# Transformer block: two attention branches, then a 32-expert routed feed-forward layer

A Trainium2 kernel in Tile, and a series of changes to it. Each change is traced through the code, then its result is given.

The kernel normalises 256 tokens, runs a softmax attention branch and a gated linear attention branch, merges them, and forms a first residual in `zx` that is normalised into `x1`. A router then builds ranks and gates, and a loop over 32 experts gathers up to 64 tokens per expert, applies `up_proj`, `act_fn` and `down_proj`, and adds the scattered result into `x1` before the last normalisation. Most large weights stream on the SP queue through `Ring`, which hands a slot to the next wanted load when `done` returns it. In the expert loop PE multiplies into eight PSUM banks, ACT and DVE evacuate them, and small intermediates live in fixed column ranges given out by `part`. Semaphores generated from the tile accesses order the engines, and a runtime `If` handles experts that receive more than 64 tokens.

## The inputs

The reference program's inputs, by name, type and shape:

~~~text
x: float32 [1, 256, 1024]
c: float32 [1, 1024]
w_ada: float32 [1, 1024, 6144]
b_ada: float32 [1, 6144]
w_in: float32 [1, 1024, 6680]
fox_f_bias: float32 [1, 8]
w_gla_gate: float32 [1, 16, 512]
b_gla_gate: float32 [1, 512]
gla_norm_g: float32 [1, 1024]
w_branch_a: float32 [1, 512, 1024]
w_branch_b: float32 [1, 1024, 1024]
w_out: float32 [1, 1024, 1024]
ln1_g: float32 [1, 1024]
ln1_b: float32 [1, 1024]
w_router: float32 [1, 1024, 32]
b_router: float32 [1, 32]
w_up: float32 [1, 32, 1024, 2048]
b_up: float32 [1, 32, 2048]
w_down: float32 [1, 32, 1024, 1024]
b_down: float32 [1, 32, 1024]
ln2_g: float32 [1, 1024]
ln2_b: float32 [1, 1024]
~~~

## The kernel

This version passes the check below. Parts that the changes do not touch are left out, as marked.

~~~python
from collections import deque
from contextlib import ExitStack
import concourse.bass as bass
import concourse.tile as tile
from concourse import mybir
from concourse.bass import ds
from concourse._compat import with_exitstack
F32 = mybir.dt.float32
F32R = mybir.dt.float32r
I32 = mybir.dt.int32
AF = mybir.ActivationFunctionType
OP = mybir.AluOpType
AX = mybir.AxisListType
D = 1024
T = 256
KC = D // 128
E = 32
CAP = 64
EPS = 1e-5
ALPHA = 2.0 ** 0.25
NEG = -3.0e38
TAKEN = -3.3e38
FAR = 4096.0
LIMIT = 7.0
SWA = 1.702
LEVELS = (32, 16, 8, 4, 2, 1)
OFF = dict(fq=0, fk=512, fv=1024, ff=1536, gq=1544, gk=2056, gv=2568, gr=3592, glr=4616,
           ga=4632, gb=5656)
BLOCKS = [("fq", 0), ("fk", 0), ("fv", 0), ("gq", 0), ("gk", 0), ("gv", 0), ("gv", 1),
          ("ga", 0), ("ga", 1), ("gr", 0), ("gr", 1), ("gb", 0), ("gb", 1)]
EXPLN = "natural_log_exp_and_others"
FLAT = "p a b -> p (a b)"
def rows(ap, n, p=128):
    return bass.AP(tensor=ap.tensor, offset=ap.offset, ap=[[0, p], [1, n]])
class Ring:
    def __init__(self, queue):
        self.queue, self.free, self.todo, self.got, self.n = queue, deque(), deque(), {}, 0
    def add_slots(self, pool, tags):
        for t in tags:
            self.free.append((pool, t))
        self.pump()
    def want(self, src, a, b):
        self.todo.append((self.n, src, a, b))
        self.n += 1
        return self.n - 1
    def slot(self):
        pool, tag = self.free.popleft()
        return pool.tile([128, 2048], F32, tag=tag, bufs=1, name="w"), (pool, tag)
    def pump(self):
        while self.free and self.todo:
            i, src, a, b = self.todo.popleft()
            t, s = self.slot()
            v = t[:, :a * b].rearrange("p (a b) -> p a b", a=a)
            self.queue.dma_start(v, src)
            self.got[i] = (v, s)
    def __getitem__(self, i):
        return self.got[i][0]
    def done(self, i):
        self.free.append(self.got.pop(i)[1])
        self.pump()
class Bufs:
    def __init__(self, pool, tag, n, shape, dt=F32):
        self.pool, self.tag, self.shape, self.dt = pool, tag, shape, dt
        self.free, self.used = deque(range(n)), {}
    def now(self, shape=None, dt=None):
        i = self.free.popleft()
        t = self.pool.tile(shape or self.shape, dt or self.dt, tag=f"{self.tag}{i}", bufs=1, name=self.tag)
        self.used[id(t)] = (t, i)
        return t
    def get(self, shape=None, dt=None):
        while not self.free:
            yield
        return self.now(shape, dt)
    def put(self, *ts):
        for t in ts:
            self.free.append(self.used.pop(id(t))[1])
class Tasks:
    def __init__(self, width):
        self.width, self.run, self.wait, self.flags = width, [], deque(), set()
    def add(self, gen, *needs):
        self.wait.append((gen, needs))
    def tick(self):
        for g in list(self.run):
            if next(g, "end") == "end":
                self.run.remove(g)
        for item in list(self.wait):
            if len(self.run) >= self.width:
                break
            if all(n in self.flags for n in item[1]):
                self.wait.remove(item)
                self.run.append(item[0])
    def busy(self):
        return bool(self.run or self.wait)
@with_exitstack
def block_kernel(ctx, tc, x, c, w_ada, b_ada, w_in, fox_f_bias, w_gla_gate, b_gla_gate, gla_norm_g,
# ... lines 96 to 98 left out
    PE, DVE, ACT, POOL, SP = nc.tensor, nc.vector, nc.scalar, nc.gpsimd, nc.sync
    PSUM = bass.MemoryType.PSUM
    xf, outf = x[0], out[0]
    wada, wi = w_ada[0], w_in[0]
    def pool(stack, name, side, space=None):
        if space is not None:
            return stack.enter_context(tc.tile_pool(name=name, bufs=1, space=space))
        return stack.enter_context(tc.tile_pool(name=name, bufs=1, side=side, reuse_waits="tile"))
# ... lines 107 to 112 left out
    ctx.enter_context(tc.manual_schedule())
    ring = Ring(SP)
    hold = {}
    side = Tasks(WIDTH)
# ... lines 117 to 124 left out
    ptb = Bufs(mx, "pT", 2, bank)
    def v2(t):
        return t.rearrange("p (a b) -> p a b", a=2)
    def three(out_, lhs, rhs, start, stop):
        (lh, ll), (rh, rl) = lhs, rhs
        PE.matmul(out_, lh, rh, start=start, stop=False, skip_group_check=True)
        PE.matmul(out_, lh, rl, start=False, stop=False, skip_group_check=True)
        PE.matmul(out_, ll, rh, start=False, stop=stop, skip_group_check=True)
    ACT.preload_act_table_set(EXPLN)
    ring.free.extend((per, f"r{i}") for i in range(RA))
    smallv = per.tile([32, 128], F32, name="smallv")
    SP.dma_start(smallv[0:8, :], c.rearrange("o (k p) -> (o k) p", p=128))
    xn = []
    for tb in range(2):
        t = gle.now()
        SP.dma_start(t, xf[tb * 128:(tb + 1) * 128, :])
        xn.append(t)
    ACT.dma_start(smallv[8:16, :], gla_norm_g.rearrange("o (k p) -> (o k) p", p=128))
    ACT.dma_start(smallv[16:32, :], b_ada[:, 0:2048].rearrange("o (k p) -> (o k) p", p=128))
    for k in range(KC):
        ring.want(wada[k * 128:(k + 1) * 128, 0:2048].rearrange("p (a b) -> p a b", a=4), 4, 512)
    def half_loads(src, nk, c0):
        return [ring.want(src[i * 512:(i + 1) * 512, c0:c0 + 512].rearrange("(k p) n -> p k n", p=128), 4, 512)
                for i in range(nk // 4)]
    slots = []
    for name, i in BLOCKS:
        for r in half_loads(wi, KC, OFF[name] + 512 * i):
            slots += [(r, 0), (r, 1)]
    for w, nk in ((w_branch_a, 4), (w_branch_b, 8), (w_out, 8)):
        for n in range(2):
            for r in half_loads(w[0], nk, n * 512):
                slots += [(r, 0), (r, 1)]
    up_i, down_i = {}, {}
    def want_up(e):
        up_i[e] = [ring.want(w_up[0, e, k * 128:(k + 1) * 128, :].rearrange("p (a b) -> p a b", a=4), 4, 512)
                   for k in range(KC)]
    def want_down(e):
        down_i[e] = [ring.want(w_down[0, e, i * 256:(i + 1) * 256, :].rearrange("(k p) n -> p k n", p=128), 2, D)
                     for i in range(4)]
    want_up(0)
    for e in range(E):
        if e + 1 < E:
            want_up(e + 1)
        want_down(e)
    ring.pump()
    fbias = mx.tile([128, 8], F32, name="fbias")
    wgg = ptb.now([17, 512])
    wr = per.tile([128, KC, E], F32, name="wr")
    br = per.tile([1, E], F32, name="br")
    bupT = per.tile([128, 16, E], F32, name="bupT")
    def small_loads():
        wfg = hold["wfg"] = sl.now([128, KC, 24])
        SP.dma_start(wfg[:, :, 0:8], wi[:, OFF["ff"]:OFF["ff"] + 8].rearrange("(k p) n -> p k n", p=128))
        SP.dma_start(wfg[:, :, 8:24], wi[:, OFF["glr"]:OFF["glr"] + 16].rearrange("(k p) n -> p k n", p=128))
        SP.dma_start(fbias, rows(fox_f_bias, 8))
        SP.dma_start(wgg[0:16], w_gla_gate[0])
        SP.dma_start(wgg[16:17], b_gla_gate)
    def tmp128(dt=F32):
        return sl.now([128, 128], dt)
    jp = tmp128(I32)
    POOL.iota(jp, pattern=[[1, 128]], base=0, channel_multiplier=-1)
    pi = tmp128(I32)
    POOL.iota(pi, pattern=[[0, 128]], base=0, channel_multiplier=1)
    ji = tmp128(I32)
    POOL.iota(ji, pattern=[[1, 128]], base=0, channel_multiplier=0)
    ident = per.tile([128, 128], F32, name="ident")
    DVE.tensor_scalar(ident, jp, 0.0, None, op0=OP.is_equal)
    eps_t = per.tile([128, 1], F32, name="eps_t")
    DVE.memset(eps_t, EPS)
    one_t = per.tile([128, 1], F32, name="one_t")
    DVE.memset(one_t, 1.0)
    sgc = mx.tile([16, 128], F32, name="sgc")
    ACT.activation(sgc[0:8], smallv[0:8], AF.Exp, scale=-1.0)
    DVE.tensor_scalar(sgc[0:8], sgc[0:8], 1.0, None, op0=OP.add)
    DVE.reciprocal(sgc[0:8], sgc[0:8])
    DVE.tensor_tensor(smallv[0:8], smallv[0:8], sgc[0:8], op=OP.mult)
    p = tr.now()
    PE.transpose(p[:, 0:32], smallv, ident[0:32, 0:32])
    cols = per.tile([128, 32], F32, name="cols")
# ... lines 204 to 209 left out
    def bn_half(st, i, src):
        DVE.bn_stats(st[:, i, :], src)
    def bn_tile():
        return per.tile([128, 2, 6], F32, tag="bn", bufs=2, name="bn")
    def moments(st):
        mv = per.tile([128, 4], F32, tag="mv", bufs=4, name="mv")
        DVE.bn_aggr(mv[:, 0:2], st.rearrange(FLAT))
        ACT.activation(mv[:, 3:4], mv[:, 1:2], AF.Ln, bias=eps_t)
        ACT.activation(mv[:, 2:3], mv[:, 3:4], AF.Exp, scale=-0.5)
        return mv
    def stats(src):
        st = bn_tile()
        for i in range(2):
            bn_half(st, i, src[:, i * 512:(i + 1) * 512])
        return moments(st)
    nT = [gst.now([128, 4, T]) for _ in range(2)]
    for tb in range(2):
        mv = stats(xn[tb])
        DVE.tensor_scalar(xn[tb], xn[tb], mv[:, 0:1], mv[:, 2:3], op0=OP.subtract, op1=OP.mult)
        for hf in range(2):
# ... lines 230 to 234 left out
            if hf:
                DVE.tensor_copy(d, s)
            else:
                ACT.activation(d, s, AF.Copy)
            tr.put(p)
# ... lines 240 to 242 left out
    strict = per.tile([128, 128], F32, name="strict")
    DVE.tensor_scalar(strict, jp, 0.0, None, op0=OP.is_gt)
    ones = per.tile([128, 128], F32, name="ones")
    DVE.memset(ones, 1.0)
    onesr = per.tile([128, 128], F32R, name="onesr")
    DVE.tensor_copy(onesr, ones)
    trior = mx.tile([128, 256], F32R, name="trior")
# ... lines 250 to 256 left out
    tri64 = mx.tile([128, 128], F32, name="tri64")
# ... lines 258 to 262 left out
    for L in LEVELS:
        m = mx.tile([128, 64], F32, name=f"lv{L}")
# ... lines 265 to 267 left out
        a = mx.tile([128, 64], F32, name="lvt", tag="lvt", bufs=2)
# ... lines 269 to 273 left out
    for k in range(KC):
        for j in range(4):
            PE.matmul(p[32 * j:32 * j + 32, :], csrep[:, k, :], ring[k][:, j, :],
                      start=(k == 0), stop=(k == KC - 1))
        ring.done(k)
        if k == 4:
            small_loads()
# ... lines 281 to 287 left out
    shc = mx.tile([128, 16], F32, name="shc")
# ... lines 289 to 293 left out
    uh = per.tile([128, KC, T], F32R, name="uh", tag="U1")
    ul = per.tile([128, KC, T], F32R, name="ul", tag="U2")
    def u_sub(k):
        DVE.tensor_tensor(ul[:, k, :], nT[k // 4][:, k % 4, :], uh[:, k, :], op=OP.subtract)
# ... lines 298 to 310 left out
    def used(s):
        whb.put(parts[s][2])
        wlb.put(parts[s][3])
        del parts[s]
    def prep(s):
        if s >= len(slots) or s in parts:
            return
        r, hf = slots[s]
        src = ring[r].rearrange(FLAT)[:, hf * 1024:(hf + 1) * 1024]
        wh, wl = whb.now(), wlb.now()
        ACT.activation(wh, src, AF.Copy)
        if s % 3 == 2 and s < 52:
            POOL.tensor_tensor(wl, src, wh, op=OP.subtract)
        else:
            DVE.tensor_tensor(wl, src, wh, op=OP.subtract)
        parts[s] = (v2(wh), v2(wl), wh, wl)
        if hf:
            ring.done(r)
    modrow = gp.tile([128, 2, 512], F32, name="modrow")
    def ada(q):
        a_ = per.tile([128, D], F32, tag="acc", bufs=1, name="acc")
        POOL.memset(a_, 0.0)
        SP.dma_start(a_[0:1], b_ada[:, q * D:(q + 1) * D])
        w = {}
        def ld(k):
            w[k] = adb.now()
            SP.dma_start(w[k], wada[k * 128:(k + 1) * 128, q * D:(q + 1) * D])
# ... lines 338 to 356 left out
    def all_ada():
# ... lines 358 to 368 left out
        yield
        DVE.tensor_copy(bupT, p.rearrange("p (a b) -> p a b", a=16))
        tr.put(p)
        adb.put(*t)
    lsg = mx.tile([128, 2, 8], F32, name="lsg")
    lsgh = mx.tile([128, 2, 8], F32R, name="lsgh")
    lsgl = mx.tile([128, 2, 8], F32R, name="lsgl")
    cum = mx.tile([128, 2, 8], F32, name="cum")
    nb = mx.tile([128, 8, T], F32, name="nb", tag="nbgr", bufs=1)
    bT = mx.tile([128, 4, T], F32, name="bT")
    bf = bT.rearrange("p h t -> p (h t)")
    def ff_mm():
        wfh, wfl = hold["wf"]
        pf = mm.now()
        for tb in range(2):
            for k in range(KC):
                s = slice(tb * 128, (tb + 1) * 128)
                three(pf[:, tb * 24:(tb + 1) * 24], (uh[:, k, s], ul[:, k, s]), (wfh[:, k, :], wfl[:, k, :]),
                      k == 0, k == KC - 1)
        return pf
    def log_sig(dst, src, tmp):
        ACT.activation(tmp, src, AF.Abs)
        ACT.activation(tmp, tmp, AF.Exp, scale=-1.0)
        ACT.activation(tmp, tmp, AF.Ln, bias=one_t)
        return lambda: DVE.scalar_tensor_tensor(dst, src, 0.0, tmp, op0=OP.min, op1=OP.subtract)
    def gates_task(pf):
        pf3 = pf[:, 0:48].rearrange("p (a b) -> p a b", a=2)
        fx = mx.tile([128, 2, 8], F32, name="fx")
        glr = mx.tile([128, 2, 16], F32, name="glr")
# ... lines 398 to 404 left out
        fa = mx.tile([128, 2, 8], F32, name="fa")
        fin = log_sig(lsg.rearrange(FLAT), fx.rearrange(FLAT), fa.rearrange(FLAT))
        yield
        glrT = mx.tile([17, T], F32, name="glrT")
# ... lines 409 to 456 left out
        def spread(h):
            r = []
            for t in (lsgh, lsgl):
                b = yield from sl.get([128, 2, 128], F32R)
                DVE.tensor_copy(b, t[:, :, h:h + 1].to_broadcast([128, 2, 128]))
                r.append(b)
            return r
# ... lines 464 to 483 left out
    gqk = gp.tile([128, 8, T], F32, name="gqk", tag="q8b", bufs=1)
    gq, gk = gqk[:, 0:4, :], gqk[:, 4:8, :]
    qf, kf = gq.rearrange("p h t -> p (h t)"), gk.rearrange("p h t -> p (h t)")
    gv = mx.tile([128, 2, D], F32, name="gv")
    acc = mx.tile([128, 2, 4, 128], F32, name="acc")
    kdT = mx.tile([128, 2, 4, 128], F32, name="kdT")
    ebl = mx.tile([128, 4, 4], F32, name="ebl")
# ... lines 491 to 505 left out
    def level_task(L):
        n = 1024 // (2 * L)
        def v(t):
            return t.rearrange("p (n two l) -> p n two l", two=2, l=L)
# ... lines 510 to 519 left out
        ke = yield from glk.get([128, 4, T])
        POOL.tensor_tensor(ke.rearrange("p h t -> p (h t)"), kf, e, op=OP.mult)
        DVE.tensor_tensor(qe.rearrange("p h a t -> p (h a t)").rearrange("p (n l) -> p n l", l=L),
                          v(qf)[:, :, 1, :], e4[:, :, 1, :], op=OP.mult)
# ... lines 524 to 542 left out
    def kd_task():
# ... lines 544 to 550 left out
        kd = yield from glk.get([128, 4, T])
        POOL.tensor_tensor(kd.rearrange("p h t -> p (h t)"), kf, ed, op=OP.mult)
        gle.put(ed)
        yield
# ... lines 555 to 566 left out
    def gla_scores():
# ... lines 568 to 580 left out
        yield
        POOL.tensor_tensor(qf, qf, eb, op=OP.mult)
        gle.put(eb)
        side.flags.add("scores")
        yield
    S = [None]
    def states_task():
        for n in range(3):
            S.append((yield from gst.get([128, 4, 256])))
        for n in range(3):
# ... lines 591 to 600 left out
            for h in range(4):
                p = ps[h // 2][:, (h % 2) * 256:(h % 2 + 1) * 256]
                if n == 0:
                    DVE.tensor_copy(S[1][:, h, :], p)
                else:
                    DVE.scalar_tensor_tensor(S[n + 1][:, h, :], S[n][:, h, :], ebl[:, h, n:n + 1], p,
                                             op0=OP.mult, op1=OP.add)
# ... lines 608 to 611 left out
    def gla_out(h):
        if h == 0:
            ybn["t"] = mx.tile([128, 8, T], F32, name="ybn", tag="nbgr", bufs=1)
# ... lines 615 to 645 left out
    def gla_outs():
        pend, todo = [], deque(range(4))
        t = 0
        while todo or pend:
            if todo and len(pend) < 2 and t % 2 == 0:
                pend.append(gla_out(todo.popleft()))
            for g in list(pend):
                if next(g, "end") == "end":
                    pend.remove(g)
            t += 1
            yield
        side.flags.add("gla")
    fqk = gp.tile([128, 8, T], F32, name="fqk", tag="q8a", bufs=1)
    fq, fk = fqk[:, 0:4, :], fqk[:, 4:8, :]
    fv = mx.tile([128, 2, 512], F32, name="fv")
    yah = gp.tile([128, 4, T], F32R, name="yah", tag="yah", bufs=1)
    yal = gp.tile([128, 4, T], F32R, name="yal", tag="yal", bufs=1)
    def fox(hp):
# ... lines 664 to 676 left out
        sm = mx.tile([128, 3, 4], F32, tag="sm", bufs=3, name="sm")
        for a, tb, n, su in units:
            DVE.scalar_tensor_tensor(su[:, 0:n], ss[a][:, tb * 128:tb * 128 + n],
                                     cum[:, tb, hp * 2 + a:hp * 2 + a + 1], nb[:, hp * 2 + a, 0:n],
                                     op0=OP.add, op1=OP.add)
            POOL.affine_select(su[:, n - 128:n], su[:, n - 128:n], pattern=[[-1, 128]],
                               compare_op=OP.is_ge, fill=NEG, base=0, channel_multiplier=1)
        sc.put(*ss)
# ... lines 685 to 706 left out
        for a in range(2):
            pT = yield from ptb.get([128, 384])
            if a:
                ACT.activation(pT, ps[a][:, 0:384], AF.Copy)
            else:
                DVE.tensor_copy(pT, ps[a][:, 0:384])
            pts.append(pT)
# ... lines 714 to 716 left out
        for sb in range(2):
            for a in range(2):
                h = hp * 2 + a
                PE.matmul(pya[a * 64:a * 64 + 64, sb * 128:T], fv[:, sb, h * 64:(h + 1) * 64],
                          pts[a][:, 256:384] if sb else pts[a][:, 0:256],
                          start=(sb == 0), stop=(sb == 1))
        ptb.put(*pts)
# ... lines 724 to 728 left out
    def fox_all():
        pend, todo = [], deque(range(4))
        t = 0
        while todo or pend:
            if todo and len(pend) < 3 and t % 4 == 0:
                pend.append(fox(todo.popleft()))
            for g in list(pend):
                if next(g, "end") == "end":
                    pend.remove(g)
            t += 1
            yield
        side.flags.add("fox")
    ybh = gp.tile([128, 8, T], F32R, name="ybh")
    ybl = gp.tile([128, 8, T], F32R, name="ybl")
    def u_of(k):
        return uh[:, k, :], ul[:, k, :]
    def mm_T(ps, part, k0, rhs, nk):
        wh, wl = part[:2]
        for kk in range(2):
            if kk:
                side.tick()
            k = k0 + kk
            for cb in range(4):
                cs = slice(cb * 128, (cb + 1) * 128)
                three(ps[cb // 2][:, (cb % 2) * T:(cb % 2 + 1) * T], (wh[:, kk, cs], wl[:, kk, cs]), rhs(k),
                      k == 0 and cb % 2 == 0, k == nk - 1)
    def mm_N(ps, part, k0, lhs, nk, tbs=(0, 1)):
        wh, wl = part[:2]
        for tb in tbs:
            if tb and len(tbs) > 1:
                side.tick()
            for kk in range(2):
                k = k0 + kk
                three(ps[tb], lhs(k, slice(tb * 128, (tb + 1) * 128)), (wh[:, kk, :], wl[:, kk, :]),
                      k == 0, k == nk - 1)
    def evac2(dsts, ps, scale):
        if scale is None:
            ACT.activation(dsts[0], ps[0], AF.Copy)
            DVE.tensor_copy(dsts[1], ps[1])
        else:
            ACT.activation(dsts[0], ps[0], AF.Copy, scale=scale)
            DVE.tensor_scalar(dsts[1], ps[1], scale, None, op0=OP.mult)
    def need(flag):
        while flag not in side.flags:
            side.tick()
    def finish(name, i, ps):
# ... lines 775 to 783 left out
        elif name in ("ga", "gb"):
            if i == 0:
                need("fox" if name == "ga" else "gla")
                hold[name] = gp.tile([128, 8, T], F32, name=name, tag=dict(ga="q8a", gb="q8b")[name], bufs=1)
            t = hold[name]
            evac2([t[:, 4 * i:4 * i + 2, :], t[:, 4 * i + 2:4 * i + 4, :]], [v2(p) for p in ps], None)
        else:
            side.add(gr_task(i, ps), "gla")
        if name != "gr":
# ... lines 793 to 813 left out
    def sig_task():
        for t in (hold["ga"], hold["gb"]):
            for i in range(4):
                ACT.activation(t[:, 2 * i:2 * i + 2, :], t[:, 2 * i:2 * i + 2, :], AF.Sigmoid)
                if i % 2:
                    yield
        side.flags.add("sig")
    LA = 2
# ... lines 822 to 830 left out
    for s in range(52):
# ... lines 832 to 837 left out
            while len(mm.free) < 2:
                side.tick()
            ps = [mm.now(), mm.now()]
        if name in ("fv", "gv"):
            mm_N(ps, parts[s], (s % 4) * 2, lambda k, t: (uh[:, k, t], ul[:, k, t]), KC)
        else:
            mm_T(ps, parts[s], (s % 4) * 2, u_of, KC)
        used(s)
        if s % 4 == 3:
            prev = (name, i, ps)
        if s == 1:
            wfg = hold["wfg"]
            wfh, wfl = hold["wf"] = [sl.now([128, KC, 24], F32R) for _ in range(2)]
            ACT.activation(wfh, wfg, AF.Copy)
            DVE.tensor_tensor(wfl, wfg, wfh, op=OP.subtract)
        if s == 3:
            pf = ff_mm()
            sl.put(hold["wfg"], *hold["wf"])
            side.run.append(gates_task(pf))
            hold["g"] = 0
        side.tick()
    finish(*prev)
    side.add(sig_task(), "gla")
    for f in ("ada5", "yb1", "sig"):
        need(f)
    st_m.close()
    late = pool(ctx, "late", "right")
    rB = pool(ctx, "ringB", "right")
    ring.add_slots(rB, [f"b{i}" for i in range(RB)])
    zx = []
    for tb in range(2):
        t = late.tile([128, D], F32, name=f"z{tb}")
        SP.dma_start(t, xf[tb * 128:(tb + 1) * 128, :])
        zx.append(t)
    ln1gb = per.tile([128, 2 * D], F32, name="ln1gb", tag="U2")
    SP.dma_start(ln1gb[:, 0:D], rows(ln1_g, D))
    SP.dma_start(ln1gb[:, D:2 * D], rows(ln1_b, D))
    SP.dma_start(wr, w_router[0].rearrange("(k p) n -> p k n", p=128))
    SP.dma_start(br, b_router)
    lnrow = late.tile([128, 512], F32, name="lnrow")
    for j in range(4):
        SP.dma_start(lnrow[32 * j:32 * j + 1], (ln2_g if j < 2 else ln2_b)[:, (j % 2) * 512:(j % 2 + 1) * 512])
    mh = late.tile([128, 8, T], F32R, name="mh", tag="M1")
    ml = late.tile([128, 8, T], F32R, name="ml", tag="M2")
    g1row = per.tile([128, D], F32, name="g1row", tag="acc", bufs=1)
    mod2 = per.tile([128, 2 * D], F32, name="mod2", tag="U1")
    g2s = late.tile([128, 512], F32, name="g2s")
    bdg = late.tile([E, D], F32, name="bdg")
    def rows_task():
        mr = [gp.tile([128, 2, 512], F32R, name="mr", tag=t, bufs=1) for t in ("yah", "yal")]
        ACT.activation(mr[0], modrow, AF.Copy)
        DVE.tensor_tensor(mr[1], modrow, mr[0], op=OP.subtract)
        SP.dma_start(bdg, b_down[0])
        yield
        dst = [g1row[:, 0:512], g1row[:, 512:1024], mod2[:, 0:512], mod2[:, 512:1024], mod2[:, 1024:1536],
               mod2[:, 1536:2048]]
        for i in range(8):
            g, j = divmod(i, 4)
            p = yield from sc.get()
            for q in range(2):
                PE.matmul(p, onesr[32 * j:32 * j + 1, :], mr[q][32 * j:32 * j + 1, g, :],
                          start=(q == 0), stop=(q == 1))
            yield
            if i in (0, 1, 4, 5):
                DVE.tensor_scalar(dst[i], p, 1.0, None, op0=OP.add)
            elif i in (2, 3):
                ACT.activation(dst[i], p, AF.Copy)
            else:
                r = slice((i - 6) * 64, (i - 6) * 64 + 64)
                DVE.tensor_scalar(g2s[r], p[r], 1.0, None, op0=OP.add)
# ... lines 908 to 912 left out
    def gate_mul(t, n, ps):
        for q in range(2):
            s = slice(n * 4 + q * 2, n * 4 + q * 2 + 2)
            DVE.tensor_tensor(t[:, s, :], t[:, s, :], v2(ps[q]), op=OP.mult)
    def merge(n):
        for q in range(2):
            s = slice(n * 4 + q * 2, n * 4 + q * 2 + 2)
            a, b = hold["ga"][:, s, :], hold["gb"][:, s, :]
            DVE.tensor_tensor(b, b, a, op=OP.add)
            ACT.activation(mh[:, s, :], b, AF.Copy)
            DVE.tensor_tensor(ml[:, s, :], b, mh[:, s, :], op=OP.subtract)
    prev = None
    for s in range(52, 64):
# ... lines 926 to 929 left out
        a = s < 56
        i = s - 52 if a else s - 56
        nk = 4 if a else 8
        per_b = nk // 2
        n, k0 = i // per_b, (i % per_b) * 2
        if k0 == 0:
            ps = [mm.now(), mm.now()]
        if a:
            mm_T(ps, parts[s], k0, lambda k: (yah[:, k, :], yal[:, k, :]), nk)
        else:
            mm_T(ps, parts[s], k0, lambda k: (ybh[:, k, :], ybl[:, k, :]), nk)
        used(s)
        if k0 == nk - 2:
            def prev(a=a, n=n, ps=ps):
                gate_mul(hold["ga"] if a else hold["gb"], n, ps)
                mm.put(*ps)
                if not a:
                    merge(n)
        if s == 55:
            side.add(rows_task(), "ada5")
        side.tick()
    prep(64 + LA)
    prev()
    while "rows" not in side.flags:
        side.tick()
    st_g.close()
    rC = pool(ctx, "ringC", "left")
    ring.add_slots(rC, [f"c{i}" for i in range(RC)])
    ACT.preload_act_table_set(EXPLN)
    pz = [[None, None], [None, None]]
    bns = [bn_tile(), bn_tile()]
    def z_half(tb, n):
        s = slice(n * 512, (n + 1) * 512)
        zt = late.tile([128, 512], F32, tag="zt", bufs=2, name="zt")
        DVE.tensor_tensor(zt, pz[tb][n], g1row[:, s], op=OP.mult)
        DVE.scalar_tensor_tensor(zx[tb][:, s], zx[tb][:, s], ALPHA, zt, op0=OP.mult, op1=OP.add)
        bn_half(bns[tb], n, zx[tb][:, s])
        mm.put(pz[tb][n])
    def m_of(k, t):
        return mh[:, k, t], ml[:, k, t]
    for s in range(64, 68):
        if s > 64:
            prep(s + LA)
        if s == 64:
            for tb in range(2):
                pz[tb][0] = mm.now()
        mm_N([pz[0][0], pz[1][0]], parts[s], (s - 64) * 2, m_of, KC)
        used(s)
    for tb in range(2):
        pz[tb][1] = mm.now()
    pn = [pz[0][1], pz[1][1]]
    for s in (68, 69):
        prep(s + LA)
        mm_N(pn, parts[s], (s - 68) * 2, m_of, KC)
        used(s)
    for tb in range(2):
        z_half(tb, 0)
        for s in (70, 71):
            mm_N(pn, parts[s], (s - 68) * 2, m_of, KC, (tb,))
    used(70)
    used(71)
    u2, x1 = [], zx
    u2t = late.tile([128, 2, D], F32, name="u2", tag="M1")
    u2T = late.tile([128, KC, T], F32, name="u2T", tag="M2")
    mvs = []
    for tb in range(2):
        z_half(tb, 1)
        mvs.append(moments(bns[tb]))
    engs = [DVE, DVE]
    for tb in range(2):
        z, mv = zx[tb], mvs[tb]
        engs[tb].scalar_tensor_tensor(z, z, mv[:, 0:1], ln1gb[:, 0:D], op0=OP.subtract, op1=OP.mult)
        engs[tb].scalar_tensor_tensor(z, z, mv[:, 2:3], ln1gb[:, D:2 * D], op0=OP.mult, op1=OP.add)
    for tb in range(2):
        z, u = zx[tb], u2t[:, tb, :]
        mv = stats(z)
        engs[tb].scalar_tensor_tensor(u, z, mv[:, 0:1], mod2[:, D:2 * D], op0=OP.subtract, op1=OP.mult)
        engs[tb].scalar_tensor_tensor(u, u, mv[:, 2:3], mod2[:, 0:D], op0=OP.mult, op1=OP.add)
        u2.append(u)
    for tb in range(2):
        for hf in range(2):
# ... lines 1011 to 1015 left out
            if hf:
                DVE.tensor_copy(d, sp)
            else:
                ACT.activation(d, sp, AF.Copy)
            tr.put(p)
    iot = late.tile([128, 2, CAP], F32, name="iot")
    POOL.iota(iot, pattern=[[0, 2], [1, CAP]], base=-int(FAR), channel_multiplier=0,
              allow_small_or_imprecise_dtypes=True)
    for tb in range(2):
        POOL.tensor_scalar(x1[tb], x1[tb], ALPHA, None, op0=OP.mult)
    gates = late.tile([128, 2, E], F32, name="gates")
    rk = late.tile([128, 2, E], F32, name="rk")
    msk = late.tile([128, 2, E], F32, name="msk")
# ... lines 1029 to 1037 left out
    for tb in range(2):
        lg = late.tile([128, E + 4], F32, tag="lg", bufs=2, name="lg")
        t8 = late.tile([128, 8], F32, tag="t8", bufs=2, name="t8")
        nm = late.tile([128, 4], F32, tag="nm", bufs=2, name="nm")
        l2 = late.tile([128, E + 4], F32, tag="l2", bufs=2, name="l2")
        ex = late.tile([128, E], F32, tag="ex", bufs=2, name="ex")
# ... lines 1044 to 1052 left out
        if tb == 0:
            PE.matmul(pr[:, 0:E], strict, msk[:, 0, :], start=True, stop=True)
            PE.matmul(pr[:, E:2 * E], ones, msk[:, 0, :], start=True, stop=False)
        else:
            PE.matmul(pr[:, E:2 * E], strict, msk[:, 1, :], start=False, stop=True)
    DVE.scalar_tensor_tensor(rk.rearrange(FLAT), msk.rearrange(FLAT), -FAR, pr[:, 0:2 * E],
# ... lines 1059 to 1067 left out
    cm = late.tile([1, 1], F32, name="cm")
    DVE.tensor_reduce(cm, cnt[0:1, 0:E], axis=AX.X, op=OP.max)
    cmi = late.tile([1, 1], I32, name="cmi")
    DVE.tensor_copy(cmi, cm)
    gT = late.tile([E, T], F32, name="gT")
# ... lines 1073 to 1080 left out
    def part(name, i, lo, n, cnt=1):
        j = turn[name] = (turn.get(name, -1) + 1) % cnt
        return e_t[i][:, lo + j * n:lo + (j + 1) * n]
    eps_ = pool(ctx, "eps", None, PSUM)
    ring.add_slots(per, ["U1", "U2"])
    ring.add_slots(late, ["M2"])
    if RD:
        rD = pool(ctx, "ringD", "right")
        ring.add_slots(rD, [f"d{i}" for i in range(RD)])
    def onehots(rank, gate):
        oh = v2(part("oh", 5, 512, 128, 2))
        og = v2(part("og", 3, 512, 256, 2))
        for tb in range(2):
            DVE.tensor_scalar(oh[:, tb, :], iot[:, 0, :], rank(tb), None, op0=OP.is_equal)
        for tb in range(2):
            DVE.tensor_scalar(og[:, tb, :], iot.rearrange(FLAT), rank(tb), gate(tb),
                              op0=OP.is_equal, op1=OP.mult)
        return oh, og
    def gather(oh):
        px = eps_.tile([128, KC, CAP], F32, tag="misc", bufs=1, name="px")
        for k in range(KC):
            for tb in range(2):
                PE.matmul(px[:, k, :], u2[tb][:, k * 128:(k + 1) * 128], oh[:, tb, :],
                          start=(tb == 0), stop=(tb == 1))
        return px
    def gathered(px):
        xT = part("xT", 2, 0, 512, 2).rearrange("p (a b) -> p a b", a=KC)
        ACT.activation(xT, px, AF.Copy)
        return xT
    def scatter_rows(og):
        pg = eps_.tile([128, 2, 128], F32, tag="misc", bufs=1, name="pg")
        for tb in range(2):
            PE.transpose(pg[:, tb, :], og[:, tb, :], ident)
        G = v2(part("G", 3, 0, 256, 2))
        ACT.activation(G, pg, AF.Copy)
        return G
    def up_proj(wu, xT, after):
        h = [eps_.tile([128, 512], F32, tag="h", bufs=2, name="h") for _ in range(2)]
        for k in range(KC):
            w = wu(k)
            for n in range(2):
                for s in range(2):
                    PE.matmul(h[n][s * 64:(s + 1) * 64, :], xT[:, k, :], w[:, s * 2 + n, :],
                              start=(k == 0), stop=(k == KC - 1))
            after(k)
        hs = part("hs", 0, 0, D)
        ACT.activation(hs[:, 0:512], h[0], AF.Copy)
        DVE.tensor_copy(hs[:, 512:1024], h[1])
        return hs
    def hidden_T(hs):
        ps = []
        for hf in range(2):
            p = eps_.tile([128, 4, 2, CAP], F32, tag="T", bufs=2, name="T")
            for q in range(4):
                k = hf * 4 + q
                PE.transpose(p[:, q].rearrange(FLAT), hs[:, k * 128:(k + 1) * 128], ident)
            ps.append(p)
        return ps
    def act_fn(ps, bup):
        a = part("act", 1, 512, 512).rearrange("p (a b) -> p a b", a=KC)
        t = []
        for hf in range(2):
            gl, li, sg = [part(*w).rearrange("p (a b) -> p a b", a=4) for w in
                          (("gl", 4, 0, 256, 2), ("li", 4, 512, 256, 2), ("sg", 5, 0, 256, 2))]
            DVE.tensor_tensor(gl, ps[hf][:, :, 0, :], bup[:, hf * 4:hf * 4 + 4].to_broadcast([128, 4, CAP]),
                              op=OP.add)
            DVE.tensor_scalar(gl, gl, LIMIT, None, op0=OP.min)
            ACT.activation(sg, gl, AF.Sigmoid, scale=SWA)
            DVE.tensor_tensor(li, ps[hf][:, :, 1, :],
                              bup[:, 8 + hf * 4:12 + hf * 4].to_broadcast([128, 4, CAP]), op=OP.add)
            DVE.tensor_scalar(li, li, LIMIT, -LIMIT, op0=OP.min, op1=OP.max)
            DVE.scalar_tensor_tensor(gl.rearrange(FLAT), li.rearrange(FLAT), 1.0, gl.rearrange(FLAT),
                                     op0=OP.add, op1=OP.mult)
            DVE.tensor_tensor(a[:, hf * 4:hf * 4 + 4, :], gl, sg, op=OP.mult)
        return a
    def down_proj(wd, a, after):
        o = eps_.tile([128, 512], F32, tag="o", bufs=1, name="o")
        for k in range(KC):
            w = wd(k)
            for s in range(2):
                PE.matmul(o[s * 64:(s + 1) * 64, :], a[:, k, :], w[:, s * 512:(s + 1) * 512],
                          start=(k == 0), stop=(k == KC - 1))
            after(k)
        os_ = part("os", 1, 0, 512)
        DVE.tensor_tensor(os_, o, g2s, op=OP.mult)
        return os_
    def add_out(tb, n, p):
        s = slice(n * 512, (n + 1) * 512)
        DVE.tensor_tensor(x1[tb][:, s], p, x1[tb][:, s], op=OP.add)
    def scatter(G, os_, follow=None):
        for tb in range(2):
            py = [eps_.tile([128, 512], F32, tag="y", bufs=2, name="py") for _ in range(2)]
            for s in range(2):
                PE.matmul(py[s], G[s * 64:(s + 1) * 64, tb, :], os_[s * 64:(s + 1) * 64, :],
                          start=True, stop=True)
            for s in range(2):
                add_out(tb, s, py[s])
            if follow:
                follow(tb)
    def sel(e):
        return onehots(lambda tb: rk[:, tb, e:e + 1], lambda tb: gates[:, tb, e:e + 1])
    def bias_out():
        for tb in range(2):
            py = [eps_.tile([128, 512], F32, tag="y", bufs=2, name="py") for _ in range(2)]
            for n in range(2):
                PE.matmul(py[n], gT[:, tb * 128:(tb + 1) * 128], bdg[:, n * 512:(n + 1) * 512],
                          start=True, stop=True)
            for n in range(2):
                add_out(tb, n, py[n])
    def overflow():
        rot = [late.tile([128, 2, E + 1], F32, tag=f"rot{i}", bufs=1, name="rot") for i in range(2)]
        for r, src in zip(rot, (rk, gates)):
            DVE.memset(r, 0.0)
            DVE.tensor_copy(r[:, :, 0:E], src)
        tags = list(ring.free)
        with tc.For_i(0, E, 1) as e:
            wu, wd = [], []
            for k in range(KC):
                pl_, tg = tags[k]
                t = pl_.tile([128, 2048], F32, tag=tg, bufs=1, name="w")
                t = t.rearrange("p (a b) -> p a b", a=4)
                SP.dma_start(t, w_up[0, ds(e, 1), k * 128:(k + 1) * 128, :]
                             .rearrange("o p (a b) -> (o p) a b", a=4))
                wu.append(t)
            for k in range(4):
                pl_, tg = tags[KC + k]
                t = pl_.tile([128, 2048], F32, tag=tg, bufs=1, name="w")
                t = t.rearrange("p (a b) -> p a b", a=2)
                SP.dma_start(t, w_down[0, ds(e, 1), k * 256:(k + 1) * 256, :]
                             .rearrange("o (k p) n -> p (o k) n", p=128))
                wd.append(t)
            bn = late.tile([16, 128], F32, tag="bn16", bufs=1, name="bn16")
            SP.dma_start(bn, b_up[0, ds(e, 1), :].rearrange("o (k p) -> (o k) p", p=128))
            pb = eps_.tile([128, 512], F32, tag="misc", bufs=1, name="pb")
            PE.transpose(pb[:, 0:16], bn, ident[0:16, 0:16])
            bu = late.tile([128, 16, 1], F32, tag="bu16", bufs=1, name="bu16")
            DVE.tensor_copy(bu[:, :, 0], pb[:, 0:16])
            for i in range(OVF0, T // CAP):
                rp = late.tile([128, 2], F32, tag="rp", bufs=2, name="rp")
                DVE.tensor_scalar(rp, rot[0][:, :, 0], -float(CAP * i), None, op0=OP.add)
                oh, og = onehots(lambda tb: rp[:, tb:tb + 1], lambda tb: rot[1][:, tb, 0:1])
                xT = gathered(gather(oh))
                G = scatter_rows(og)
                hs = up_proj(lambda k: wu[k], xT, lambda k: None)
                a = act_fn(hidden_T(hs), bu)
                scatter(G, down_proj(lambda k: wd[k // 2][:, k % 2, :], a, lambda k: None))
            for r in rot:
                tmp = late.tile([128, 2, E], F32, tag="rtmp", bufs=2, name="rtmp")
                DVE.tensor_copy(tmp, r[:, :, 1:E + 1])
                DVE.tensor_copy(r[:, :, 0:E], tmp)
    oh, og = sel(0)
    xT = gathered(gather(oh))
    acts, Gs, last = {}, {}, None
    def down(e):
        return down_proj(lambda k: ring[down_i[e][k // 2]][:, k % 2, :], acts.pop(e),
                         lambda k: ring.done(down_i[e][k // 2]) if k % 2 else None)
    for e in range(E if OVF0 else 0):
        cur_og = og
        if e + 1 < E:
            oh, og = sel(e + 1)
        hs = up_proj(lambda k: ring[up_i[e][k]], xT, lambda k: ring.done(up_i[e][k]))
        if e:
            os_ = down(e - 1)
        hT = hidden_T(hs)
        if e + 1 < E:
            px = gather(oh)
        acts[e] = act_fn(hT, bupT[:, :, e:e + 1])
        if e + 1 < E:
            xT = gathered(px)
        if e == 0:
            bias_out()
        else:
            scatter(Gs.pop(e - 1), os_)
        Gs[e] = scatter_rows(cur_og)
    if OVF0:
        scatter(Gs.pop(E - 1), down(E - 1))
    most = nc.values_load(cmi[0:1, 0:1], min_val=0, max_val=T,
                          skip_runtime_bounds_check_because="a count of at most T tokens")
    with tc.If(most > CAP * OVF0):
        overflow()
    ln2gb, _ = ring.slot()
    ACT.preload_act_table_set(EXPLN)
    for j in range(4):
        p = eps_.tile([128, 512], F32, tag="h", bufs=2, name="h")
        PE.matmul(p, ones[32 * j:32 * j + 1, :], lnrow[32 * j:32 * j + 1, :], start=True, stop=True)
        ACT.activation(ln2gb[:, j * 512:(j + 1) * 512], p, AF.Copy)
    for tb in range(2):
        z, eng = x1[tb], engs[tb]
        mv = stats(z)
        eng.scalar_tensor_tensor(z, z, mv[:, 0:1], ln2gb[:, 0:D], op0=OP.subtract, op1=OP.mult)
        eng.scalar_tensor_tensor(z, z, mv[:, 2:3], ln2gb[:, D:2 * D], op0=OP.mult, op1=OP.add)
        SP.dma_start(outf[tb * 128:(tb + 1) * 128, :], z)
RA, RB, RC, RD = 3, 5, 5, 0
WIDTH = 4
SLB = 6
OVF0 = 1
_INS = ['x', 'c', 'w_ada', 'b_ada', 'w_in', 'fox_f_bias', 'w_gla_gate', 'b_gla_gate', 'gla_norm_g',
        'w_branch_a', 'w_branch_b', 'w_out', 'ln1_g', 'ln1_b', 'w_router', 'b_router',
        'w_up', 'b_up', 'w_down', 'b_down', 'ln2_g', 'ln2_b']
_OUTS = [((1, 256, 1024), 'float32')]
def kernel(**inputs):
    import numpy as _np
    import concourse.bacc as _bacc
    import concourse.tile as _tile
    from concourse import mybir as _mybir
    from concourse.bass_utils import run_bass_kernel_spmd as _run
    nc = _bacc.Bacc("TRN2", target_bir_lowering=False, num_devices=1)
    arrays, args = {}, []
    for name in _INS:
        a = _np.ascontiguousarray(inputs[name])
        arrays[f"in_{name}_dram"] = a
        args.append(nc.dram_tensor(f"in_{name}_dram", a.shape, _mybir.dt.from_np(a.dtype), kind="ExternalInput").ap())
    for i, (shape, dtype) in enumerate(_OUTS):
        dt = _mybir.dt.from_np(_np.dtype(dtype))
        args.append(nc.dram_tensor(f"out_{i}_dram", shape, dt, kind="ExternalOutput").ap())
# ... lines 1296 to 1301 left out
~~~

## The check

Each version is built for the chip and then run in the instruction-level simulator with its race detector on. The run must end, and the outputs must be finite and agree with the reference within bounds. A version can fail by a data race (a PSUM bank conflict among them), a semaphore race, a deadlock, NaN or inf, wrong values, a read of memory that it has not written, or a refusal by the build. The simulator fills memory that was never written with NaN and refuses most reads of bytes that still belong to an earlier tile. Tile gives a tile its slot at its first write; tiles of one tag take their slots in the order in which the code first writes them, while other ready work may be reordered; a deadlock over slots is found when the kernel is built.

## Change 1, to the kernel above

~~~diff
--- before.py
+++ after.py
@@ -155,17 +155,11 @@
             for r in half_loads(w[0], nk, n * 512):
                 slots += [(r, 0), (r, 1)]
     up_i, down_i = {}, {}
-    def want_up(e):
+    for e in range(E):
         up_i[e] = [ring.want(w_up[0, e, k * 128:(k + 1) * 128, :].rearrange("p (a b) -> p a b", a=4), 4, 512)
                    for k in range(KC)]
-    def want_down(e):
         down_i[e] = [ring.want(w_down[0, e, i * 256:(i + 1) * 256, :].rearrange("(k p) n -> p k n", p=128), 2, D)
                      for i in range(4)]
-    want_up(0)
-    for e in range(E):
-        if e + 1 < E:
-            want_up(e + 1)
-        want_down(e)
     ring.pump()
     fbias = mx.tile([128, 8], F32, name="fbias")
     wgg = ptb.now([17, 512])
@@ -1230,30 +1224,23 @@
                 DVE.tensor_copy(r[:, :, 0:E], tmp)
     oh, og = sel(0)
     xT = gathered(gather(oh))
-    acts, Gs, last = {}, {}, None
-    def down(e):
-        return down_proj(lambda k: ring[down_i[e][k // 2]][:, k % 2, :], acts.pop(e),
-                         lambda k: ring.done(down_i[e][k // 2]) if k % 2 else None)
     for e in range(E if OVF0 else 0):
-        cur_og = og
+        cur_og, cur_xT = og, xT
         if e + 1 < E:
             oh, og = sel(e + 1)
-        hs = up_proj(lambda k: ring[up_i[e][k]], xT, lambda k: ring.done(up_i[e][k]))
-        if e:
-            os_ = down(e - 1)
-        hT = hidden_T(hs)
+        hs = up_proj(lambda k: ring[up_i[e][k]], cur_xT, lambda k: ring.done(up_i[e][k]))
         if e + 1 < E:
             px = gather(oh)
-        acts[e] = act_fn(hT, bupT[:, :, e:e + 1])
+        hT = hidden_T(hs)
+        a = act_fn(hT, bupT[:, :, e:e + 1])
         if e + 1 < E:
             xT = gathered(px)
         if e == 0:
             bias_out()
-        else:
-            scatter(Gs.pop(e - 1), os_)
-        Gs[e] = scatter_rows(cur_og)
-    if OVF0:
-        scatter(Gs.pop(E - 1), down(E - 1))
+        G = scatter_rows(cur_og)
+        os_ = down_proj(lambda k: ring[down_i[e][k // 2]][:, k % 2, :], a,
+                        lambda k: ring.done(down_i[e][k // 2]) if k % 2 else None)
+        scatter(G, os_)
     most = nc.values_load(cmi[0:1, 0:1], min_val=0, max_val=T,
                           skip_runtime_bounds_check_because="a count of at most T tokens")
     with tc.If(most > CAP * OVF0):
~~~

The change requests each expert's up weights and then its down weights in expert order, and runs `down_proj` and `scatter` of an expert inside its own iteration instead of one iteration later. Two things are to be checked: whether each `ring[...]` read finds its tile in `ring.got` under the new `want` order, and whether the `part` regions and the single `misc` bank keep their contents until their last reader.

`RA, RB, RC, RD = 3, 5, 5, 0` gives 13 slots, and `U1`, `U2` and `M2` bring 16. Indices now ascend as eight up loads and four down loads per expert. The loop reads `ring[up_i[e][k]]` for eight `k` with a `ring.done` after each, then the four down tiles with a `done` after every odd `k`. Reads therefore follow the `want` order, so the index being read is the oldest outstanding one. `pump` takes `todo` from the left whenever a slot is free, so that index is in `ring.got`.

`gather(oh)` fills the `misc` bank, and `gathered(px)` copies it out before `scatter_rows(cur_og)` takes the bank for `pg`, which is copied into `G` in the same function. `og` alternates between two 256-column ranges: `sel(e + 1)` writes one while `cur_og` lies in the other, and `scatter_rows(cur_og)` reads it before the next `sel`. `xT` alternates over two 512-column ranges. `hs`, `act` and `os` have one range each, written and last read inside one iteration. `oh`, `G`, `gl`, `li` and `sg` have two ranges each, and each range is last read before its turn comes round again. Every region keeps its contents.

Verdict: it passes the check.

Result: the version passed the check.

## Change 2, to the kernel above

~~~diff
--- before.py
+++ after.py
@@ -155,17 +155,11 @@
             for r in half_loads(w[0], nk, n * 512):
                 slots += [(r, 0), (r, 1)]
     up_i, down_i = {}, {}
-    def want_up(e):
+    for e in range(E):
         up_i[e] = [ring.want(w_up[0, e, k * 128:(k + 1) * 128, :].rearrange("p (a b) -> p a b", a=4), 4, 512)
                    for k in range(KC)]
-    def want_down(e):
         down_i[e] = [ring.want(w_down[0, e, i * 256:(i + 1) * 256, :].rearrange("(k p) n -> p k n", p=128), 2, D)
                      for i in range(4)]
-    want_up(0)
-    for e in range(E):
-        if e + 1 < E:
-            want_up(e + 1)
-        want_down(e)
     ring.pump()
     fbias = mx.tile([128, 8], F32, name="fbias")
     wgg = ptb.now([17, 512])
~~~

The change requests expert weights as up then down for each expert in turn, and leaves the expert loop, which runs `up_proj` of one expert before `down` of the previous one, as it was. Two things are to be checked: whether every `ring[up_i[e][k]]` is in `ring.got` when `up_proj` reads it, and whether no load on `SP` waits for a slot whose release depends on a load queued behind it.

The slots number 3 + 5 + 5 plus `U1`, `U2` and `M2`, which is 16. Before iteration 0 they hold up 0 (8), down 0 (4) and four of up 1. `up_proj` of expert 0 returns eight, so `pump` brings the rest of up 1 and down 1: now down 0 (4), up 1 (8), down 1 (4). Iteration 1 reads up 1, all present, and its eight returns bring up 2. `down(0)` then finds its four tiles and returns them to down 2, leaving down 1, up 2, down 2. This state repeats with `e`, and a read of up `e` needs at most 4 + 8 = 12 of the 16 slots.

`ring.done` is called through `after(k)`, behind the last matmul on the tile it releases. The new load waits for those matmuls. They need their own tile, whose load stands earlier on `SP`, together with `xT` or `acts`, and PSUM banks evacuated by instructions written earlier. Every wait points backwards in the code, so no circle over slots can form.

Verdict: it passes the check.

Result: the version passed the check.

## Change 3, on top of change 1

~~~diff
--- before.py
+++ after.py
@@ -155,11 +155,17 @@
             for r in half_loads(w[0], nk, n * 512):
                 slots += [(r, 0), (r, 1)]
     up_i, down_i = {}, {}
-    for e in range(E):
+    def want_up(e):
         up_i[e] = [ring.want(w_up[0, e, k * 128:(k + 1) * 128, :].rearrange("p (a b) -> p a b", a=4), 4, 512)
                    for k in range(KC)]
+    def want_down(e):
         down_i[e] = [ring.want(w_down[0, e, i * 256:(i + 1) * 256, :].rearrange("(k p) n -> p k n", p=128), 2, D)
                      for i in range(4)]
+    want_up(0)
+    for e in range(E):
+        if e + 1 < E:
+            want_up(e + 1)
+        want_down(e)
     ring.pump()
     fbias = mx.tile([128, 8], F32, name="fbias")
     wgg = ptb.now([17, 512])
~~~

The change requests the up weights of the next expert ahead of the down weights of the current one, while the loop still finishes each expert within its own iteration. Two things are to be checked: whether every `ring[down_i[e][k // 2]]` is in `ring.got` when `down_proj` reads it, and whether no load on `SP` waits for a slot whose release depends on a load queued behind it.

With 3 + 5 + 5 ring slots plus `U1`, `U2` and `M2`, 16 tiles fit. The `want` order is up 0, up 1, down 0, up 2, down 1 and so on, so before iteration 0 the slots hold up 0 (8) and up 1 (8). `up_proj` of expert 0 returns eight slots, and `pump` fills them with down 0 (4) and four tiles of up 2. `down_proj` then finds all four of its tiles, and their slots go to the other four of up 2. Iteration 1 starts with up 1 and up 2, the same shape. In general, of the tiles not yet returned, down `e` lies behind only the eight of up `e + 1`, so 12 slots suffice; for expert 31 nothing lies ahead of it.

Down 0 loads into slots of up 0 and waits for matmuls of `up_proj` that come before it in the code. Those matmuls use tiles loaded earlier on `SP`. The last four loads of up 2 wait for `down_proj` of expert 0, whose tiles are also queued before them. No load waits on one behind it.

Verdict: it passes the check.

Result: the version passed the check.

## Change 4, on top of change 1

~~~diff
--- before.py
+++ after.py
@@ -956,7 +956,7 @@
         s = slice(n * 512, (n + 1) * 512)
         zt = late.tile([128, 512], F32, tag="zt", bufs=2, name="zt")
         DVE.tensor_tensor(zt, pz[tb][n], g1row[:, s], op=OP.mult)
-        DVE.scalar_tensor_tensor(zx[tb][:, s], zx[tb][:, s], ALPHA, zt, op0=OP.mult, op1=OP.add)
+        DVE.tensor_tensor(zx[tb][:, s], zx[tb][:, s], zt, op=OP.add)
         bn_half(bns[tb], n, zx[tb][:, s])
         mm.put(pz[tb][n])
     def m_of(k, t):
~~~

The change replaces the fused multiply-and-add on `zx` in `z_half` with a plain addition of `zt`. Two things are to be checked: whether `zx` already holds the residual scaled by `ALPHA` when `z_half` adds `zt`, and whether the later `POOL.tensor_scalar` on `x1` supplies only the factor that belongs to the second residual.

The tiles of `zx` are filled by `SP.dma_start(t, xf[tb * 128:(tb + 1) * 128, :])` and appended directly afterwards, so each enters the list as plain `x`. In the version it starts from, `z_half` multiplies `zx[tb][:, s]` by `ALPHA`, 2 to the power 0.25 or about 1.189, and adds `zt` in one instruction. The new `DVE.tensor_tensor(zx[tb][:, s], zx[tb][:, s], zt, op=OP.add)` leaves the tile's contents unscaled. All four calls, two `tb` by two `n`, lose 0.189 times the residual from the sum that `bn_half` reads.

`x1` is the same list as `zx`, but `POOL.tensor_scalar(x1[tb], x1[tb], ALPHA, None, op0=OP.mult)` stands after both `ln1gb` steps have overwritten the tiles. It scales the normalised value for the second residual, to which `add_out` adds the expert rows. It cannot restore the weight of `x` against `zt`: normalising divides the whole sum by one deviation, so their ratio stays wrong. `u2` is computed from it too, and the output differs.

Verdict: it gives wrong values.

Result: the version gave wrong values.

~~~text
output 0 (1, 256, 1024): relative error 8.548e-02 (under 2e-2 is asked for); farthest at (0, 19, 92): -5.148873805999756 for 1.3934688568115234
~~~
